# A change to a kernel

A Trainium2 kernel in raw Bass. Each change is traced through the code before it is run; then its result is given, and at the end why.

## The inputs

From the reference program:

~~~python
D_MODEL = 1024
BATCH = 1
SEQ = 1024
DEPTH = 1
HEAD_DIM = 64
N_Q_HEADS = 16
N_KV_HEADS = 4
Q_PER_KV = N_Q_HEADS // N_KV_HEADS
ATTN_WIDTH = N_Q_HEADS * HEAD_DIM
KV_WIDTH = N_KV_HEADS * HEAD_DIM
DILATED_PATTERNS = ((128, 1), (512, 4), (2048, 16))
ATTN_BLOCK = 128
ROPE_THETA = 10000.0
SSM_HEADS = 16
SSM_HEAD_DIM = 64
SSM_WIDTH = SSM_HEADS * SSM_HEAD_DIM
SSM_STATE = 128
SSM_GROUPS = 2
SSM_HEADS_PER_GROUP = SSM_HEADS // SSM_GROUPS
BC_WIDTH = SSM_GROUPS * SSM_STATE
CONV_WIDTH = 4
CONV_CHANNELS = SSM_WIDTH + 2 * BC_WIDTH
SSD_CHUNK = 128
DT_MIN = 0.001
DT_MAX = 0.1
A_INIT_MIN = 1.0
A_INIT_MAX = 16.0
MIX_WIDTH = ATTN_WIDTH + SSM_WIDTH
IN_SPLITS = (
    ATTN_WIDTH,
    ATTN_WIDTH + KV_WIDTH,
    ATTN_WIDTH + 2 * KV_WIDTH,
    ATTN_WIDTH + 2 * KV_WIDTH + CONV_CHANNELS,
    ATTN_WIDTH + 2 * KV_WIDTH + CONV_CHANNELS + SSM_WIDTH,
)
IN_PROJ_COLS = IN_SPLITS[-1] + SSM_HEADS
D_FF = 2816
MACARON_WEIGHT = 0.5
NORM_EPS = 1e-6
~~~

The reference program's inputs, by name, type and shape:

~~~text
x: float32 [1, 1024, 1024]
positions: int32 [1, 1024]
ffn1_pre_norm: float32 [1, 1024]
ffn1_w_gate: float32 [1, 1024, 2816]
ffn1_w_up: float32 [1, 1024, 2816]
ffn1_w_down: float32 [1, 2816, 1024]
ffn1_post_norm: float32 [1, 1024]
mix_pre_norm: float32 [1, 1024]
w_in: float32 [1, 1024, 4112]
conv_w: float32 [1, 4, 1536]
conv_b: float32 [1, 1536]
dt_bias: float32 [1, 16]
a_log: float32 [1, 16]
d_skip: float32 [1, 16]
ssm_norm: float32 [1, 1024]
w_out: float32 [1, 2048, 1024]
mix_post_norm: float32 [1, 1024]
ffn2_pre_norm: float32 [1, 1024]
ffn2_w_gate: float32 [1, 1024, 2816]
ffn2_w_up: float32 [1, 1024, 2816]
ffn2_w_down: float32 [1, 2816, 1024]
ffn2_post_norm: float32 [1, 1024]
~~~

## The kernel

This version passes the check below. Parts that the changes do not touch are left out, as marked.

~~~python
from contextlib import ExitStack
import numpy as np
import concourse.bass as bass
from concourse import mybir
F32 = mybir.dt.float32
FR = mybir.dt.float32r
I32 = mybir.dt.int32
ALU = mybir.AluOpType
ACT = mybir.ActivationFunctionType
P = 128
S = 1024
D = 1024
KT = D // P
HALF = 512
NH2 = S // HALF
FF = 2816
FT = FF // P
FG = FT // 2
HD = 64
HEADS = 16
KVH = 4
CH = S // P
# ... lines 23 to 29 left out
NORM_COLS = {"ffn1_pre": 0, "ffn1_post": 8, "mix_pre": 16, "mix_post": 24, "ffn2_pre": 32, "ffn2_post": 40}
CONVW, CONVB, SSMN, DSK, INVF, EPSC = 48, 96, 108, 116, 124, 125
NCOLS = 126
# ... lines 33 to 41 left out
def build(nc, a):
    with ExitStack() as ctx:
        sems = {}
        def sem(name):
            if name[:3] in ("f1_", "f2_"):
                name = "ff_" + name[3:]
            if name not in sems:
                sems[name] = ctx.enter_context(nc.semaphore(name))
            return sems[name]
        map_base = -(-nc.sbuf_base // 64) * 64
        def at(name, kb, shape, dt=F32):
            return nc.alloc_sbuf_tensor_at(name, shape, dt, offset=map_base + int(kb * KB))
        def wait(eng, name, value):
            if not isinstance(value, int) or value > 0:
                eng.wait_ge(sem(name), value + (FFN_COUNTS[name[3:]] if name[:3] == "f2_" else 0))
        nh = at("norm_hi", 0, [P, KT, S], FR)
        nl = at("norm_lo", 32, [P, KT, S], FR)
# ... lines 59 to 64 left out
        raww = at("raw_tile", 152, [P, KT, P])
        wh = at("tile_hi", 156, [P, 2, KT, P], FR)
        wl = at("tile_lo", 164, [P, 2, KT, P], FR)
# ... lines 68 to 75 left out
        rb = at("rstd_rows", 192, [P, S])
        cos = at("cos", 196, [P, S])
        sin = at("sin", 200, [P, S])
# ... lines 79 to 81 left out
        rot = at("rot", 205.5, [P, P])
        cols = at("cols", 206, [P, NCOLS])
        rc0 = at("rms_col", 206.5, [P, CH])
        rc = at("rstd_col", 206.53125, [P, CH])
        hcols = at("half_post_cols", 206.5625, [P, 48])
        ang = at("angle", 172, [P, S])
        turns = at("turns", 176, [P, S])
        qh = at("q_hi", 64, [P, 2, S], FR)
        ql = at("q_lo", 72, [P, 2, S], FR)
        kh = at("k_hi", 80, [P, S], FR)
        kl = at("k_lo", 84, [P, S], FR)
        vg = at("v_hi_lo", 88, [P, CH, 2, HD], FR)
        pe0 = at("probs_even", 92, [P, 4, 7 * P])
        pe1 = at("probs_odd", 106, [P, 4, 8 * P])
        pth = at("probs_t_hi", 122, [P, 2, 4, P], FR)
        ptl = at("probs_t_lo", 126, [P, 2, 4, P], FR)
        attg = at("att_group", 130, [P, 2, S])
        mask = at("mask", 138, [P, S])
        vall = at("v_all", 142, [P, CH, 256])
        dtr = at("dt_raw", 150, [P, CH, HEADS])
        nmax = at("neg_max", 150.5, [P, 8])
# ... lines 103 to 110 stand in the diff
        xbc = at("xbc", 64, [P, XBC_T, S])
        cv = at("conv_in", 112, [P, 2, S + 4])
        ct = at("conv_out", 121, [P, 2, S])
        zt = at("z_scaled", 129, [P, 2, S])
# ... lines 115 to 133 left out
        psum = ctx.enter_context(nc.psum_tensor("psum", [P, 8, 512], F32))
        def banks(b, n=1):
            return psum[:, b:b + n, :].rearrange("p b n -> p (b n)")
        x1 = nc.dram_tensor("x1_scratch", (KT, P, S), F32).ap()
# ... lines 138 to 140 left out
        cum = nc.dram_tensor("cum_scratch", (P, P), F32).ap()
        def past(t, name):
            per = {"in": 16 * KT // 2, "out": 16 * KT, "a_sq": 2 * KT, "a_sum": 2 * KT}.get(name, KT)
            return per * (int(t[1]) if name in ("hi", "lo", "sq", "sum") else int(t[1]) - 1)
        RSTD = {t: n + 1 for n, t in enumerate(
            ("t0_pre", "t1_post", "t1_pre", "gt0", "gt1", "t2_post", "t2_pre", "t3_post"))}
        def tile_of(ap, n):
            return ap[bass.ds(n, 1)].rearrange("a p ... -> (a p) ...") if not isinstance(n, int) else ap[n]
        block = ctx.enter_context(nc.Block())
        def rstd_pe_cols(pe, ready, value):
            pe.wait_ge(sem(ready), value)
            for c in range(CH):
                mm = pe.matmul(psum[:, 6, c:c + 1], sqs[:, c * P:(c + 1) * P], ones[:, 0:1], start=True, stop=True)
            mm.then_inc(sem("rstd_sum_cols"), 1)
        def rstd_act(act, t, n):
            act.wait_ge(sem("rstd_sum_cols"), RSTD[t])
            act.activation(rc0[:], psum[:, 6, 0:CH], ACT.Sqrt, bias=cols[:, EPSC:EPSC + 1], scale=1.0 / n)\
               .then_inc(sem("rstd_rms"), 1)
            act.wait_ge(sem("rstd_row_mm"), RSTD[t])
            act.copy(rb[:], banks(4, 2)).then_inc(sem("rstd_rb"), 1)
        def rstd_dve(v, t):
            v.wait_ge(sem("rstd_rms"), RSTD[t])
            v.reciprocal(rc[:], rc0[:]).then_inc(sem("rstd_rc"), 1)
            v.wait_ge(sem("rstd_rc"), RSTD[t])
            v.tensor_tensor(diag[:], ident[:].unsqueeze(1).to_broadcast([P, CH, P]),
                            rc[:].unsqueeze(2).to_broadcast([P, CH, P]), ALU.mult).then_inc(sem("rstd_diag"), 1)
        def rstd_pe_rows(pe, t):
            pe.wait_ge(sem("rstd_diag"), RSTD[t])
            for h in range(NH2):
                mm = pe.matmul(banks(4 + h), ones[:], diag[:, 4 * h:4 * h + 4, :].rearrange("p a b -> p (a b)"),
                               start=True, stop=True)
            mm.then_inc(sem("rstd_row_mm"), 1)
        def post_act(act, t, done, base):
            for h in range(NH2):
                for d in range(KT):
                    n = past(t, "a_sq") + h * KT + d
                    wait(act, done, base + h * KT + d + 1)
                    if h or d >= 4:
# ... lines 179 to 195 stand in the diff
                                       in1=nh[:, k, :].bitcast(F32), op0=ALU.mult, op1=ALU.subtract)\
                 .then_inc(sem("turn_lo"), 1)
            for k in range(KT):
                if post is not None:
                    v.wait_ge(sem("rstd_rb"), RSTD[t + "_post"])
                    v.tensor_tensor(acc[:, k, :], acc[:, k, :], rb[:], ALU.mult).then_inc(sem("turn_scaled"), 1)
                    v.wait_ge(sem(f"turn_in{k % 2}"), past(t, "in") + 16 * (k // 2 + 1))
                    v.wait_ge(sem("turn_scaled"), past(t, "scaled") + k + 1)
                    v.scalar_tensor_tensor(out=acc[:, k, :], in0=acc[:, k, :], scalar=post[:, k:k + 1],
# ... lines 205 to 213 stand in the diff
                else:
                    act.wait_ge(sem(f"x_in{k}"), 16)
                act.activation(nh[:, k, :], acc[:, k, :], ACT.Copy, scale=cols[:, pre + k:pre + k + 1])\
                   .then_inc(sem("turn_hi"), 1)
# ... lines 218 to 223 stand in the diff
                if k == 0:
                    g.tensor_copy(sqs[:], sq[:, 0, :]).then_inc(sem("turn_sum"), 1)
                else:
                    g.wait_ge(sem("turn_sum"), past(t, "sum") + k)
                    g.tensor_tensor(sqs[:], sqs[:], sq[:, k % 2, :], ALU.add).then_inc(sem("turn_sum"), 1)
        def ffn_sp(sp, p, wgu, wd, start):
            start(sp)
            sp.dma_start(rawg[:], wgu[0]).then_inc(sem(p + "_gu_in"), 16)
            sp.dma_start(raww[:], wd[0]).then_inc(sem(p + "_d_in"), 16)
# ... lines 233 to 237 left out
        def ffn_pe(pe, p, t):
# ... lines 239 to 243 left out
            def body(i, first):
                for s in range(2):
                    wait(pe, p + "_gu_lo", 2 * i + s + 1)
                    if first and s == 0:
                        for k in range(KT):
                            pe.wait_ge(sem("turn_lo"), past(t, "lo") + k + 1)
                            for h in range(NH2):
                                for m in range(2):
                                    mm = pair(2 * h + m, s, m, k, h)
# ... lines 253 to 267 left out
                        pe.wait_ge(sem("rstd_rb"), RSTD[t + "_pre"])
# ... lines 269 to 282 left out
        def down_dve(v, p, i, first, last=False, t=None, between=None):
# ... lines 284 to 308 left out
        def ffn_act(act, p, t, between):
            def gu_hi(j, s, used):
                wait(act, p + "_gu_in", 16 * j + 16)
                wait(act, p + "_gu_mm", used)
                act.copy(guh[:, s], rawg[:]).then_inc(sem(p + "_gu_hi"), 1)
            def d_hi(j, s, used):
                wait(act, p + "_d_in", 16 * j + 16)
                wait(act, p + "_down_mm", used)
                act.copy(wh[:, s], raww[:]).then_inc(sem(p + "_d_hi"), 1)
            def body(i, more):
                for s in range(2):
                    for h in range(NH2):
# ... lines 321 to 326 left out
                        act.copy(acth[:, s, h * HALF:(h + 1) * HALF], tu[:]).then_inc(sem(p + "_act_hi"), 1)
                    if more:
                        gu_hi(2 * i + 2 + s, s, 4 * i + 2 * s + 2)
# ... lines 330 to 339 stand in the diff
                body(i, True)
            body(FG - 1, False)
            yield
        def ffn_dve(v, p, t, t_next, between):
            def gu_lo(j, s):
                wait(v, p + "_gu_hi", j + 1)
                v.tensor_tensor(gul[:, s], rawg[:], guh[:, s].bitcast(F32), ALU.subtract).then_inc(sem(p + "_gu_lo"), 1)
            def d_lo(j, s):
                wait(v, p + "_d_hi", j + 1)
                v.tensor_tensor(wl[:, s], raww[:], wh[:, s].bitcast(F32), ALU.subtract).then_inc(sem(p + "_d_lo"), 1)
            def body(i, first, more):
                for s in range(2):
                    for h in range(NH2):
# ... lines 353 to 358 left out
                        v.tensor_tensor(tu[:], banks(2 * h + 1), rb[:, x], ALU.mult).then_inc(sem(p + "_up"), 1)
                        wait(v, p + "_up", u + 1)
                        wait(v, p + "_silu", u + 1)
                        v.tensor_tensor(tu[:], ts[:], tu[:], ALU.mult).then_inc(sem(p + "_prod"), 1)
                        wait(v, p + "_act_hi", u + 1)
                        v.tensor_tensor(actl[:, s, x], tu[:], acth[:, s, x].bitcast(F32), ALU.subtract)\
                         .then_inc(sem(p + "_act_lo"), 1)
                    if more and s == 0:
                        gu_lo(2 * i + 2, 0)
                down_dve(v, p, i, first, not more, t_next, (lambda: gu_lo(2 * i + 3, 1)) if more else None)
# ... lines 369 to 378 stand in the diff
            with v.Fori(1, FG - 1) as i:
                body(i, False, True)
            body(FG - 1, False, False)
            yield
        FFN_ACC = 16 * (FG - 1)
# ... lines 384 to 404 left out
        def proj_pe(pe, q, n, slot, bank, gate=None, free=None):
            pe.wait_ge(sem(q + "_w_lo"), n + 1)
            for h in range(NH2):
# ... lines 408 to 410 left out
                for k in range(KT):
                    if gate and h == 0:
                        pe.wait_ge(sem("turn_lo"), past(gate, "lo") + k + 1)
                    pe.matmul(banks(bank + h), wh[:, slot, k, :], nh[:, k, x], start=(k == 0), stop=False)
                    pe.matmul(banks(bank + h), wh[:, slot, k, :], nl[:, k, x], start=False, stop=False)
                    mm = pe.matmul(banks(bank + h), wl[:, slot, k, :], nh[:, k, x], start=False, stop=(k == KT - 1))
                mm.then_inc(sem(q + "_mm"), 1)
        def w_hi(act, q, n, slot, used):
            act.wait_ge(sem(q + "_w_in"), 16 * n + 16)
            wait(act, q + "_mm", used)
            act.copy(wh[:, slot], raww[:]).then_inc(sem(q + "_w_hi"), 1)
        def w_lo(v, q, n, slot):
            v.wait_ge(sem(q + "_w_hi"), n + 1)
            v.tensor_tensor(wl[:, slot], raww[:], wh[:, slot].bitcast(F32), ALU.subtract).then_inc(sem(q + "_w_lo"), 1)
        def w_sp(sp, q, src, count):
            sp.dma_start(raww[:], src[0]).then_inc(sem(q + "_w_in"), 16)
            with sp.Fori(1, count) as n:
# ... lines 428 to 485 stand in the diff
                    pe.matmul(o, qh[b:b + 64, hh // 2, q], kl[b:b + 64, ks], start=False, stop=False)
                    mm = pe.matmul(o, ql[b:b + 64, hh // 2, q], kh[b:b + 64, ks], start=False, stop=True)
                mm.then_inc(sem("at_score"), 1)
            def turn(i, j):
                n = NT * g + cnt(i, j)
                if j == 0:
                    pe.wait_ge(sem("at_norm"), 32 * g + 4 * i + 4)
                wait(pe, "at_t_lo", n - 1)
                for hh in range(4):
                    mm = pe.transpose(psum[:, 4 + cnt(i, j) % 2, hh * P:(hh + 1) * P],
                                      probs(i, hh)[:, j * P:(j + 1) * P], ident[:])
                mm.then_inc(sem("at_t_mm"), 1)
            def values(i, j):
                n = NT * g + cnt(i, j)
# ... lines 500 to 603 stand in the diff
                wait(v, "at_norm", n - 3)
                v.sem_inc(sem("at_softmax_go"), 1)
                v.wait_ge(sem("mask_in"), 16)
                v.tensor_tensor_reduce(probs(i, hh)[:, 0:w], banks(2 * (hh % 2), 2)[:, 0:w], mask[:, S - w:S],
                                       -1.0, 3.0e38, ALU.add, ALU.min, nmax[:, c:c + 1]).then_inc(sem("at_max"), 1)
            def recip(i, hh):
# ... lines 610 to 654 stand in the diff
                    wait(pe, "xz_read", 2 * n - 2)
                proj_pe(pe, "xz", n, s, 2 * s, None, free)
            pe.wait_ge(sem("at_max"), 32 * KVH)
# ... lines 658 to 712 left out
            v.wait_ge(sem("att_out"), 16 * KVH)
# ... lines 714 to 886 left out
                v.wait_ge(sem("rstd_rb"), RSTD[f"gt{g}"])
# ... lines 888 to 914 left out
            pe.wait_ge(sem("rstd_rb"), RSTD["gt0"])
# ... lines 916 to 964 left out
            pe.wait_ge(sem("rstd_rb"), RSTD["gt1"])
# ... lines 966 to 970 left out
        def _(sp):
            sp.dma_start(cols[:], a["cols"]).then_inc(sem("consts_in"), 16)
# ... lines 973 to 979 left out
            sp.dma_start(raww[:], a["d1"][0]).then_inc(sem("f1_d_in"), 16)
            sp.dma_start(sin[:].bitcast(I32), a["pos"]).then_inc(sem("pos_in"), 16)
            with sp.Fori(1, FT) as j:
                wait(sp, "f1_gu_lo", j)
                sp.dma_start(rawg[:], tile_of(a["gu1"], j)).then_inc(sem("f1_gu_in"), 16)
                wait(sp, "f1_d_lo", j)
# ... lines 986 to 1010 stand in the diff
            sp.dma_start(mixed[2 * KVH - 2:2 * KVH].rearrange("t p s -> p t s"), attg[:]).then_inc(sem("att_out"), 16)
            with sp.Fori(1, XBC_T) as n:
                sp.wait_ge(sem("xz_w_lo"), n)
                sp.dma_start(raww[:], tile_of(a["w_xz"], n)).then_inc(sem("xz_w_in"), 16)
            for n in range(Z_T):
                if XBC_T + n < XBC_T + Z_T:
                    sp.wait_ge(sem("xz_w_lo"), XBC_T + n)
                    sp.dma_start(raww[:], a["w_xz"][XBC_T + n]).then_inc(sem("xz_w_in"), 16)
# ... lines 1019 to 1029 left out
            def rows_in(c):
                src = cum[bass.ds(c * HEADS, HEADS)] if not isinstance(c, int) else cum[c * HEADS:(c + 1) * HEADS]
# ... lines 1032 to 1047 left out
            sp.wait_ge(sem("att_out"), 16 * KVH)
# ... lines 1049 to 1052 left out
            sp.wait_ge(sem("turn_out"), past("t2", "out"))
            turn_sp(sp, "t2", x1, x2)
            with sp.Fori(1, FT) as j:
                wait(sp, "f2_gu_lo", j)
                sp.dma_start(rawg[:], tile_of(a["gu2"], j)).then_inc(sem("f2_gu_in"), 16)
                wait(sp, "f2_d_lo", j)
                sp.dma_start(raww[:], tile_of(a["d2"], j)).then_inc(sem("f2_d_in"), 16)
            sp.wait_ge(sem("turn_out"), past("t3", "out"))
            turn_sp(sp, "t3", x2, a["out"])
            sp.wait_ge(sem("turn_out"), past("t3", "out") + 16 * KT)
        @block.tensor
        def _(pe):
            pe.wait_ge(sem("consts_in"), 16 * 5)
# ... lines 1066 to 1074 stand in the diff
            with pe.Fori(1, CH) as c:
                ssd_pe(pe, c)
            gate_pe(pe)
            out_pe(pe)
            rstd_pe_cols(pe, "turn_a_sum", past("t2", "a_sum") + 2 * KT)
            rstd_pe_rows(pe, "t2_post")
            ffn_pe(pe, "f2", "t2")
            rstd_pe_cols(pe, "turn_a_sum", past("t3", "a_sum") + 2 * KT)
            rstd_pe_rows(pe, "t3_post")
# ... lines 1084 to 1099 stand in the diff
            att_act(act, KVH - 1, False, False)
            xz_act(act)
            ssd_prep_act(act)
            ssd_act(act, 0)
            with act.Fori(1, CH) as c:
                ssd_act(act, c)
            gate_act(act)
# ... lines 1107 to 1115 stand in the diff
            rstd_act(act, "t3_post", D)
        @block.vector
        def _(v):
# ... lines 1119 to 1133 stand in the diff
            att_dve(v, KVH - 1, False, False)
            xz_dve(v)
            ssd_prep_dve(v)
            ssd_dve(v, 0)
            with v.Fori(1, CH) as c:
                ssd_dve(v, c)
            v.wait_ge(sem("sd_yt"), CH)
# ... lines 1141 to 1149 stand in the diff
            turn_dve(v, "t3", hcols[:, 40:48], None)
        @block.gpsimd
# ... lines 1152 to 1160 stand in the diff
            turn_pool(g, "t2")
def shape_constants():
    r = np.arange(P)
    ident = np.eye(P)
    tri = (r[:, None] <= r[None, :]) * 1.0
    rot = np.zeros((P, P))
# ... lines 1167 to 1226 left out
~~~

## The check

Each version is built for the chip and then run in the instruction-level simulator with its race detector on. The run must end, and the outputs must be finite and agree with the reference within bounds. A version can fail by a data race, a semaphore race, a deadlock, NaN or inf, wrong values, a read of memory that it has not written, or a refusal by the build. The simulator fills memory that was never written with NaN and refuses most reads of bytes that still belong to an earlier tile. The race detector takes semaphore waits and drains, with what follows from them, as order. Queue order serves between TensorE's matmuls and transposes, except in the row-tile case below; on another engine it does not order a compute instruction's write after an earlier compute instruction's read, whatever the distance. It also counts as data races, when nothing orders them, two engines on one PSUM bank and 32-partition quadrant, reads included; two matmuls from different row tiles of one tiling mode into one bank and quadrant; and two Pool instructions in which different Q7 cores both read or both write the same 16 partitions, the cores being counted from each operand's start partition. A wait on an engine's compute instruction covers its earlier compute instructions. Most reads of SBUF or PSUM bytes last written under another tensor's name are refused, padding included.

## Change 1, to the kernel above

~~~diff
--- before.py
+++ after.py
@@ -103,8 +103,8 @@
         den = at("denom", 150.53125, [P, 8])
         rden = at("denom_recip", 150.5625, [P, 8])
         qr = at("q_raw", 172, [P, S])
-        qt = at("q_rotated", 176, [P, S])
-        ovt = at("out_lo_part", 180, [64, HALF])
+        qn = at("q_k_next", 176, [P, 3, S])
+        ovt = at("out_lo_part", 188, [64, HALF])
         vraw = at("v_weights_raw", 92, [P, KT, 272])
         vwh = at("v_weights_hi", 101, [P, KT, 272], FR)
         vwl = at("v_weights_lo", 110, [P, KT, 272], FR)
@@ -179,17 +179,18 @@
                         act.wait_ge(sem("turn_a_sum"), n - 3)
                     act.activation(sqa[:, d % 4, :], acc[:, d, h * HALF:(h + 1) * HALF], ACT.Square)\
                        .then_inc(sem("turn_a_sq"), 1)
-        def turn_sp(sp, t, src, dst):
+        def turn_sp(sp, t, src, dst, after=lambda k: None):
             sp.wait_ge(sem("turn_a_sum"), past(t, "a_sum") + 2 * KT)
             for k in range(KT):
                 if k >= 2:
                     sp.wait_ge(sem("turn_x"), past(t, "x") + k - 1)
                     sp.dma_start(dst[k - 2], acc[:, k - 2, :]).then_inc(sem("turn_out"), 16)
                 sp.dma_start(xs[:, k % 2, :], src[k]).then_inc(sem(f"turn_in{k % 2}"), 16)
+                after(k)
             for k in range(KT - 2, KT):
                 sp.wait_ge(sem("turn_x"), past(t, "x") + k + 1)
                 sp.dma_start(dst[k], acc[:, k, :]).then_inc(sem("turn_out"), 16)
-        def turn_dve(v, t, post, pre):
+        def turn_dve(v, t, post, pre, after=lambda k: None):
             def lo(k):
                 v.wait_ge(sem("turn_hi"), past(t, "hi") + k + 1)
                 v.scalar_tensor_tensor(out=nl[:, k, :], in0=acc[:, k, :], scalar=cols[:, pre + k:pre + k + 1],
@@ -205,9 +206,11 @@
                                            in1=xs[:, k % 2, :], op0=ALU.mult, op1=ALU.add).then_inc(sem("turn_x"), 1)
                 if pre is not None and k >= 1:
                     lo(k - 1)
+                    after(k - 1)
             if pre is not None:
                 lo(KT - 1)
-        def turn_act(act, t, post, pre):
+                after(KT - 1)
+        def turn_act(act, t, post, pre, after=lambda k: None):
             for k in range(KT):
                 if post is not None:
                     act.wait_ge(sem("turn_x"), past(t, "x") + k + 1)
@@ -218,6 +221,7 @@
                 if k >= 2:
                     act.wait_ge(sem("turn_sum"), past(t, "sum") + k - 1)
                 act.activation(sq[:, k % 2, :], acc[:, k, :], ACT.Square).then_inc(sem("turn_sq"), 1)
+                after(k)
         def turn_pool(g, t):
             for k in range(KT):
                 g.wait_ge(sem("turn_sq"), past(t, "sq") + k + 1)
@@ -330,10 +334,8 @@
                 if more:
                     for s in range(2):
                         d_hi(2 * i + 2 + s, s, 16 * i + 16)
-            for s in range(2):
-                gu_hi(s, s, 0)
-                d_hi(s, s, 0)
-            yield
+            yield lambda k: {0: lambda: gu_hi(0, 0, 0), 5: lambda: d_hi(0, 0, 0), 6: lambda: gu_hi(1, 1, 0),
+                             7: lambda: d_hi(1, 1, 0)}.get(k, lambda: None)()
             body(0, True)
             between(act)
             with act.Fori(1, FG - 1) as i:
@@ -369,10 +371,8 @@
                 if more:
                     for s in range(2):
                         d_lo(2 * i + 2 + s, s)
-            for s in range(2):
-                gu_lo(s, s)
-                d_lo(s, s)
-            yield
+            yield lambda k: {0: lambda: gu_lo(0, 0), 5: lambda: d_lo(0, 0), 6: lambda: gu_lo(1, 1),
+                             7: lambda: d_lo(1, 1)}.get(k, lambda: None)()
             v.wait_ge(sem("rstd_rb"), RSTD[t + "_pre"])
             body(0, True, True)
             between(v)
@@ -428,58 +428,88 @@
                 sp.wait_ge(sem(q + "_w_lo"), n)
                 sp.dma_start(raww[:], tile_of(src, n)).then_inc(sem(q + "_w_in"), 16)
         NT = sum(i + 1 for i in range(CH))
+        PIECES_OF_UNIT = (2, 2, 2, 2, 1, 1, 0, 0)
         def cnt(i, j):
             return sum(x + 1 for x in range(i)) + j
-        def events(i):
-            half = (i + 1) // 2
-            nxt = [("score", i + 1, hh) for hh in range(4)] if i + 1 < CH else []
-            blocks = [("block", i, j) for j in range(i + 1)]
-            return nxt[:2] + blocks[:half] + nxt[2:] + blocks[half:]
+        def att_events(more):
+            ev = [("split",)] + [("score", 0, hh) for hh in range(4)]
+            if more:
+                ev += [("w", 0), ("piece", 0), ("w", 1), ("piece", 1)]
+            n = 2
+            for i in range(CH):
+                half = (i + 1) // 2
+                nxt = [("score", i + 1, hh) for hh in range(4)] if i + 1 < CH else []
+                unit = nxt[:2] + [("block", i, j) for j in range(half)] + nxt[2:] + [("block", i, j) for j in range(half, i + 1)]
+                if more:
+                    for x in range(PIECES_OF_UNIT[i]):
+                        unit.insert(min(2 + 3 * x, len(unit)), ("piece", n))
+                        if n == 2:
+                            unit.insert(min(4, len(unit)), ("w", 2))
+                        n += 1
+                if i:
+                    unit.insert(unit.index(("block", i, 0)) + 1, ("end", i - 1))
+                ev += unit
+            return ev
+        FIRST_GROUP = ([("piece", n) for n in range(8)] + [("w", 2)]
+                       + [x for n in range(4) for x in (("v", 2 * n), ("piece", 8 + n), ("v", 2 * n + 1))])
         def probs(i, hh):
             return (pe1 if i % 2 else pe0)[:, hh, :]
-        def att_pe(pe, g, first):
-            for t in range(3):
-                def free(h, t=t):
-                    if t < 2:
-                        wait(pe, "at_max", 32 * g)
-                    else:
-                        wait(pe, "at_t_lo", NT * g)
-                proj_pe(pe, "at", 3 * g + t, t % 2, 2 * t, "t1" if first and t == 0 else None, free)
-                if first and t == 1:
-                    rstd_pe_cols(pe, "turn_sum", past("t1", "sum") + KT)
-                    rstd_pe_rows(pe, "t1_pre")
-                    pe.wait_ge(sem("rstd_rb"), RSTD["t1_pre"])
-            for t in range(3):
-                pe.wait_ge(sem("at_raw"), 6 * g + 2 * t + 2)
-                if t == 0:
-                    wait(pe, "at_ov_add", 16 * g)
-                    if first:
-                        pe.wait_ge(sem("rstd_rms"), RSTD["t1_pre"])
-                else:
-                    pe.wait_ge(sem("at_sin"), 3 * g + t)
-                for h in range(NH2):
-                    mm = pe.matmul(banks(6 + h), rot[:], qr[:, h * HALF:(h + 1) * HALF], start=True, stop=True)
-                mm.then_inc(sem("at_rot"), 1)
-            if first:
+        def piece_pe(pe, g, n, inc=1):
+            t, rotated, h = n // 4, n % 4 >= 2, n % 2
+            x = slice(h * HALF, (h + 1) * HALF)
+            wait(pe, "pj_read", 12 * g + n)
+            if rotated:
+                mm = pe.matmul(banks(7), rot[:], qr[:, x], start=True, stop=True)
+            else:
+                pe.wait_ge(sem("at_w_lo"), 3 * g + t + 1)
+                for k in range(KT):
+                    pe.matmul(banks(7), wh[:, t % 2, k, :], nh[:, k, x], start=(k == 0), stop=False)
+                    pe.matmul(banks(7), wh[:, t % 2, k, :], nl[:, k, x], start=False, stop=False)
+                    mm = pe.matmul(banks(7), wl[:, t % 2, k, :], nh[:, k, x], start=False, stop=(k == KT - 1))
+            mm.then_inc(sem("pj_mm"), inc)
+        def first_group_pe(pe):
+            pe.wait_ge(sem("at_w_lo"), 2)
+            for k in range(KT):
+                pe.wait_ge(sem("turn_lo"), past("t1", "lo") + k + 1)
+                for t in range(2):
+                    for h in range(NH2):
+                        x = slice(h * HALF, (h + 1) * HALF)
+                        o = banks(2 * t + h)
+                        pe.matmul(o, wh[:, t, k, :], nh[:, k, x], start=(k == 0), stop=False)
+                        pe.matmul(o, wh[:, t, k, :], nl[:, k, x], start=False, stop=False)
+                        mm = pe.matmul(o, wl[:, t, k, :], nh[:, k, x], start=False, stop=(k == KT - 1))
+            mm.then_inc(sem("pj_mm"), 2)
+            rstd_pe_cols(pe, "turn_sum", past("t1", "sum") + KT)
+            rstd_pe_rows(pe, "t1_pre")
+            for e in FIRST_GROUP:
+                if e[0] == "v":
+                    v_pe(pe, e[1])
+                elif e[0] == "piece" and e[1] not in (0, 1, 4, 5):
+                    piece_pe(pe, 0, e[1], 3 if e[1] == 3 else 1)
+        def v_pe(pe, c):
+            if c == 0:
                 pe.wait_ge(sem("v_w_lo"), 1)
-                for c in range(CH):
-                    if c >= 4:
-                        pe.wait_ge(sem("v_read"), 2 * (c - 3))
-                    x = slice(c * P, (c + 1) * P)
-                    for k in range(KT):
-                        o = psum[:, c % 4, 0:272]
-                        pe.matmul(o, nh[:, k, x], vwh[:, k, :], start=(k == 0), stop=False)
-                        pe.matmul(o, nh[:, k, x], vwl[:, k, :], start=False, stop=False)
-                        mm = pe.matmul(o, nl[:, k, x], vwh[:, k, :], start=False, stop=(k == KT - 1))
-                    mm.then_inc(sem("v_mm"), 1)
+                pe.wait_ge(sem("rstd_rb"), RSTD["t1_pre"])
+            if c >= 2:
+                pe.wait_ge(sem("v_read"), 2 * (c - 1))
+            x = slice(c * P, (c + 1) * P)
+            o = psum[:, 4 + c % 2, 0:272]
+            for k in range(KT):
+                pe.matmul(o, nh[:, k, x], vwh[:, k, :], start=(k == 0), stop=False)
+                pe.matmul(o, nh[:, k, x], vwl[:, k, :], start=False, stop=False)
+                mm = pe.matmul(o, nl[:, k, x], vwh[:, k, :], start=False, stop=(k == KT - 1))
+            mm.then_inc(sem("v_mm"), 1)
+        def att_pe(pe, g, first, more):
             def score(i, hh):
                 n = 32 * g + 4 * i + hh
-                if first and i == 0 and hh < 2:
-                    pe.wait_ge(sem("v_read"), 2 * CH)
+                if i == 0 and hh == 0:
+                    pe.wait_ge(sem("at_qk_lo"), 3 * g + 3)
+                    if first:
+                        pe.wait_ge(sem("v_read"), 2 * CH)
                 wait(pe, "at_max", n - 1)
                 b, w = 64 * (hh % 2), (i + 1) * P
                 for c in range(0, w, 512):
-                    o = psum[:, 2 * (n % 2 if isinstance(n, int) else hh % 2) + c // 512, 0:min(512, w - c)]
+                    o = psum[:, 2 * (hh % 2) + c // 512, 0:min(512, w - c)]
                     q = slice(i * P, (i + 1) * P)
                     ks = slice(c, min(c + 512, w))
                     pe.matmul(o, qh[b:b + 64, hh // 2, q], kh[b:b + 64, ks], start=True, stop=False)
@@ -500,104 +530,111 @@
                 s = cnt(i, j) % 2
                 pe.wait_ge(sem("at_t_lo"), n + 1)
                 if j == 0:
-                    wait(pe, "at_ov_add", 2 * (8 * g + i - 1))
+                    wait(pe, "at_ov_add", 2 * (8 * g + i))
                     pe.wait_ge(sem("at_v_lo"), g + 1)
-                pe.matmul(banks(6 + i % 2), vg[:, j].rearrange("p a d -> p (a d)"),
-                          pth[:, s].rearrange("p a d -> p (a d)"), start=(j == 0), stop=False)
-                pe.matmul(banks(6 + i % 2), vg[:, j].rearrange("p a d -> p (a d)"),
-                          ptl[:, s].rearrange("p a d -> p (a d)"), start=False, stop=(j == i))\
+                v_hl = vg[:, j].rearrange("p a d -> p (a d)")
+                pe.matmul(banks(6), v_hl, pth[:, s].rearrange("p a d -> p (a d)"), start=(j == 0), stop=False)
+                pe.matmul(banks(6), v_hl, ptl[:, s].rearrange("p a d -> p (a d)"), start=False, stop=(j == i))\
                   .then_inc(sem("at_pv"), 1)
-            pe.wait_ge(sem("at_qk_lo"), 3 * g + 3)
-            for hh in range(4):
-                score(0, hh)
             last = None
-            for i in range(CH):
-                for kind, x, y in events(i):
-                    if kind == "score":
-                        score(x, y)
-                    else:
-                        turn(x, y)
-                        if last:
-                            values(*last)
-                        last = (x, y)
+            for e in att_events(more):
+                if e[0] == "score":
+                    score(e[1], e[2])
+                elif e[0] == "piece":
+                    piece_pe(pe, g + 1, e[1])
+                elif e[0] == "block":
+                    turn(e[1], e[2])
+                    if last:
+                        values(*last)
+                    last = e[1:]
             values(*last)
+        def att_w_hi(act, g, t):
+            used = 12 * g + 2 if t == 2 else 12 * (g - 1) + (10 if t == 0 else 6)
+            act.wait_ge(sem("at_w_in"), 16 * (3 * g + t) + 16)
+            wait(act, "pj_mm", used)
+            act.copy(wh[:, t % 2], raww[:]).then_inc(sem("at_w_hi"), 1)
+        def first_group_act(act):
+            act.wait_ge(sem("v_in"), 16)
+            act.copy(vwh[:], vraw[:]).then_inc(sem("v_w_hi"), 1)
+            att_w_hi(act, 0, 2)
         def att_act(act, g, first, more):
-            w_hi(act, "at", 3 * g + 2, 0, 6 * g + 2)
-            if first:
-                rstd_act(act, "t1_pre", D)
-                act.wait_ge(sem("v_in"), 16)
-                act.copy(vwh[:], vraw[:]).then_inc(sem("v_w_hi"), 1)
-            for t in range(3):
-                act.wait_ge(sem("at_sum"), 3 * g + t + 1)
-                o = qh[:, t, :] if t < 2 else kh[:]
-                act.copy(o, qt[:]).then_inc(sem("at_qk_hi"), 1)
-            if more:
-                w_hi(act, "at", 3 * g + 3, 0, 6 * g + 6)
-                w_hi(act, "at", 3 * g + 4, 1, 6 * g + 6)
-            if first:
-                act.wait_ge(sem("v_read"), 2 * CH)
-            wait(act, "at_pv", NT * g)
-            act.copy(vg[:, :, 0, :], vall[:, :, bass.ds(g * HD, HD)]).then_inc(sem("at_v_hi"), 1)
             def soft(i, hh):
                 n, c = 32 * g + 4 * i + hh, 4 * (i % 2) + hh
                 act.wait_ge(sem("at_max"), n + 1)
                 pr = probs(i, hh)[:, 0:(i + 1) * P]
                 act.activation(pr, pr, ACT.Exp, bias=nmax[:, c:c + 1], scale=-1.0, accum_out=den[:, c:c + 1])\
                    .then_inc(sem("at_exp"), 1)
-            for hh in range(4):
-                soft(0, hh)
-            for i in range(CH):
-                for kind, x, y in events(i):
-                    if kind == "score":
-                        soft(x, y)
-                    else:
-                        n, s = NT * g + cnt(x, y), cnt(x, y) % 2
-                        act.wait_ge(sem("at_t_mm"), n + 1)
-                        wait(act, "at_pv", n - 1)
-                        act.copy(pth[:, s].rearrange("p a d -> p (a d)"), banks(4 + s)).then_inc(sem("at_t_hi"), 1)
-                act.wait_ge(sem("at_pv"), NT * g + cnt(i, i) + 1)
-                wait(act, "at_ov_add", 2 * (8 * g + i))
-                act.copy(ovt[:], psum[64:128, 6 + i % 2, :]).then_inc(sem("at_ov_lo"), 1)
+            for e in att_events(more):
+                if e[0] == "split":
+                    act.wait_ge(sem("at_sum"), 6 * g + 6)
+                    wait(act, "at_score", 32 * g)
+                    if first:
+                        act.wait_ge(sem("turn_out"), past("t2", "out"))
+                    for t in (2, 0, 1):
+                        act.copy(qh[:, t, :] if t < 2 else kh[:], qn[:, t, :]).then_inc(sem("at_qk_hi"), 1)
+                    if first:
+                        act.wait_ge(sem("v_read"), 2 * CH)
+                    wait(act, "at_pv", NT * g)
+                    act.copy(vg[:, :, 0, :], vall[:, :, bass.ds(g * HD, HD)]).then_inc(sem("at_v_hi"), 1)
+                elif e[0] == "score":
+                    soft(e[1], e[2])
+                elif e[0] == "w":
+                    att_w_hi(act, g + 1, e[1])
+                elif e[0] == "block":
+                    n, s = NT * g + cnt(*e[1:]), cnt(*e[1:]) % 2
+                    act.wait_ge(sem("at_t_mm"), n + 1)
+                    wait(act, "at_pv", n - 1)
+                    act.copy(pth[:, s].rearrange("p a d -> p (a d)"), banks(4 + s)).then_inc(sem("at_t_hi"), 1)
+                elif e[0] == "end":
+                    unit_end_act(act, g, e[1])
+            unit_end_act(act, g, CH - 1)
+        def unit_end_act(act, g, i):
+            act.wait_ge(sem("at_pv"), NT * g + cnt(i, i) + 1)
+            wait(act, "at_ov_add", 2 * (8 * g + i))
+            act.copy(ovt[:], psum[64:128, 6, :]).then_inc(sem("at_ov_lo"), 1)
+        def unit_end_dve(v, g, i):
+            v.wait_ge(sem("at_ov_lo"), 8 * g + i + 1)
+            if i == 0:
+                wait(v, "att_out", 16 * g)
+            for par in range(2):
+                ov = psum[0:64, 6, :].rearrange("p (t a q) -> p t a q", t=2, a=2)[:, :, par, :]
+                tv = ovt[:].rearrange("p (t a q) -> p t a q", t=2, a=2)[:, :, par, :]
+                v.tensor_tensor(attg[64 * par:64 * par + 64, :, i * P:(i + 1) * P], ov, tv, ALU.add)\
+                 .then_inc(sem("at_ov_add"), 1)
+        def piece_dve(v, g, n, bank=7):
+            t, rotated, h = n // 4, n % 4 >= 2, n % 2
+            x = slice(h * HALF, (h + 1) * HALF)
+            m = 2 * (3 * g + t)
+            v.wait_ge(sem("pj_mm"), 12 * g + n + 1)
+            if rotated:
+                v.wait_ge(sem("at_cos"), m + h + 1)
+                v.tensor_tensor(qr[:, x], banks(bank), sin[:, x], ALU.mult).then_inc(sem("pj_read"), 1)
+                v.wait_ge(sem("pj_read"), 12 * g + n + 1)
+                v.tensor_tensor(qn[:, t, x], qn[:, t, x], qr[:, x], ALU.add).then_inc(sem("at_sum"), 1)
+            else:
+                wait(v, "at_sum", m)
+                v.scalar_tensor_tensor(out=qr[:, x], in0=banks(bank), scalar=0.125 if t < 2 else 1.0,
+                                       in1=rb[:, x], op0=ALU.mult, op1=ALU.mult).then_inc(sem("pj_read"), 1)
+        def first_group_dve(v):
+            rstd_dve(v, "t1_pre")
+            v.wait_ge(sem("v_w_hi"), 1)
+            v.tensor_tensor(vwl[:], vraw[:], vwh[:].bitcast(F32), ALU.subtract).then_inc(sem("v_w_lo"), 1)
+            v.wait_ge(sem("rstd_rb"), RSTD["t1_pre"])
+            for e in FIRST_GROUP:
+                if e[0] == "w":
+                    w_lo(v, "at", 2, 0)
+                elif e[0] == "piece":
+                    n = e[1]
+                    piece_dve(v, 0, n, {0: 0, 1: 1, 4: 2, 5: 3}.get(n, 7))
+                else:
+                    c = e[1]
+                    v.wait_ge(sem("v_mm"), c + 1)
+                    o = psum[:, 4 + c % 2, :]
+                    v.tensor_scalar(vall[:, c, :], o[:, 0:256], rc[:, c:c + 1], None, ALU.mult)\
+                     .then_inc(sem("v_read"), 1)
+                    v.tensor_scalar(dtr[:, c, :], o[:, 256:272], rc[:, c:c + 1], None, ALU.mult)\
+                     .then_inc(sem("v_read"), 1)
         def att_dve(v, g, first, more):
-            w_lo(v, "at", 3 * g + 2, 0)
-            if first:
-                rstd_dve(v, "t1_pre")
-                v.wait_ge(sem("rstd_rb"), RSTD["t1_pre"])
-            for t in range(3):
-                n = 3 * g + t
-                for h in range(NH2):
-                    x = slice(h * HALF, (h + 1) * HALF)
-                    v.wait_ge(sem("at_mm"), 2 * n + h + 1)
-                    wait(v, "at_rot", n)
-                    wait(v, "at_sum", n)
-                    v.scalar_tensor_tensor(out=qr[:, x], in0=banks(2 * t + h), scalar=0.125 if t < 2 else 1.0,
-                                           in1=rb[:, x], op0=ALU.mult, op1=ALU.mult).then_inc(sem("at_raw"), 1)
-                v.wait_ge(sem("at_raw"), 2 * n + 2)
-                wait(v, "at_qk_lo", n)
-                v.tensor_tensor(qt[:], qr[:], cos[:], ALU.mult).then_inc(sem("at_cos"), 1)
-                v.wait_ge(sem("at_rot"), n + 1)
-                v.wait_ge(sem("at_cos"), n + 1)
-                v.tensor_tensor(qr[:], banks(6, 2), sin[:], ALU.mult).then_inc(sem("at_sin"), 1)
-                v.wait_ge(sem("at_sin"), n + 1)
-                v.tensor_tensor(qt[:], qt[:], qr[:], ALU.add).then_inc(sem("at_sum"), 1)
-                v.wait_ge(sem("at_qk_hi"), n + 1)
-                ho, lo = (qh[:, t, :], ql[:, t, :]) if t < 2 else (kh[:], kl[:])
-                v.tensor_tensor(lo, qt[:], ho.bitcast(F32), ALU.subtract).then_inc(sem("at_qk_lo"), 1)
-            if first:
-                v.wait_ge(sem("v_w_hi"), 1)
-                v.tensor_tensor(vwl[:], vraw[:], vwh[:].bitcast(F32), ALU.subtract).then_inc(sem("v_w_lo"), 1)
-                for c in range(CH):
-                    v.wait_ge(sem("v_mm"), c + 1)
-                    v.tensor_scalar(vall[:, c, :], psum[:, c % 4, 0:256], rc[:, c:c + 1], None, ALU.mult)\
-                     .then_inc(sem("v_read"), 1)
-                    v.tensor_scalar(dtr[:, c, :], psum[:, c % 4, 256:272], rc[:, c:c + 1], None, ALU.mult)\
-                     .then_inc(sem("v_read"), 1)
-            if more:
-                w_lo(v, "at", 3 * g + 3, 0)
-                w_lo(v, "at", 3 * g + 4, 1)
-            v.wait_ge(sem("at_v_hi"), g + 1)
-            v.tensor_tensor(vg[:, :, 1, :], vall[:, :, bass.ds(g * HD, HD)], vg[:, :, 0, :].bitcast(F32), ALU.subtract)\
-             .then_inc(sem("at_v_lo"), 1)
             def soft(i, hh):
                 n, c, w = 32 * g + 4 * i + hh, 4 * (i % 2) + hh, (i + 1) * P
                 v.wait_ge(sem("at_score"), n + 1)
@@ -610,45 +647,58 @@
                 n, c = 32 * g + 4 * i + hh, 4 * (i % 2) + hh
                 v.wait_ge(sem("at_exp"), n + 1)
                 v.reciprocal(rden[:, c:c + 1], den[:, c:c + 1]).then_inc(sem("at_rden"), 1)
-            for hh in range(4):
-                soft(0, hh)
-            for hh in range(4):
-                recip(0, hh)
-            for i in range(CH):
-                todo = []
-                for kind, x, y in events(i):
-                    if kind == "score":
-                        soft(x, y)
-                        todo.append((x, y))
-                    else:
-                        for z in todo:
-                            recip(*z)
-                        todo = []
-                        n, s = NT * g + cnt(x, y), cnt(x, y) % 2
-                        v.wait_ge(sem("at_t_hi"), n + 1)
-                        v.tensor_tensor(ptl[:, s].rearrange("p a d -> p (a d)"), banks(4 + s),
-                                        pth[:, s].rearrange("p a d -> p (a d)").bitcast(F32), ALU.subtract)\
-                         .then_inc(sem("at_t_lo"), 1)
-                for z in todo:
-                    recip(*z)
-                v.wait_ge(sem("at_ov_lo"), 8 * g + i + 1)
-                if i == 0:
-                    wait(v, "att_out", 16 * g)
-                for par in range(2):
-                    ov = psum[0:64, 6 + i % 2, :].rearrange("p (t a q) -> p t a q", t=2, a=2)[:, :, par, :]
-                    tv = ovt[:].rearrange("p (t a q) -> p t a q", t=2, a=2)[:, :, par, :]
-                    v.tensor_tensor(attg[64 * par:64 * par + 64, :, i * P:(i + 1) * P], ov, tv, ALU.add)\
-                     .then_inc(sem("at_ov_add"), 1)
-        def att_pool(gp, g):
+            todo = []
+            for e in att_events(more):
+                if e[0] == "score":
+                    if len(todo) > 1:
+                        recip(*todo.pop(0))
+                    soft(e[1], e[2])
+                    todo.append(e[1:])
+                    continue
+                if e[0] != "w":
+                    for z in todo:
+                        recip(*z)
+                    todo = []
+                if e[0] == "split":
+                    for m, t in enumerate((2, 0, 1)):
+                        v.wait_ge(sem("at_qk_hi"), 3 * g + m + 1)
+                        ho, lo = (qh[:, t, :], ql[:, t, :]) if t < 2 else (kh[:], kl[:])
+                        v.tensor_tensor(lo, qn[:, t, :], ho.bitcast(F32), ALU.subtract).then_inc(sem("at_qk_lo"), 1)
+                    v.wait_ge(sem("at_v_hi"), g + 1)
+                    v.tensor_tensor(vg[:, :, 1, :], vall[:, :, bass.ds(g * HD, HD)], vg[:, :, 0, :].bitcast(F32),
+                                    ALU.subtract).then_inc(sem("at_v_lo"), 1)
+                elif e[0] == "w":
+                    w_lo(v, "at", 3 * (g + 1) + e[1], e[1] % 2)
+                elif e[0] == "piece":
+                    piece_dve(v, g + 1, e[1])
+                elif e[0] == "block":
+                    n, s = NT * g + cnt(*e[1:]), cnt(*e[1:]) % 2
+                    v.wait_ge(sem("at_t_hi"), n + 1)
+                    v.tensor_tensor(ptl[:, s].rearrange("p a d -> p (a d)"), banks(4 + s),
+                                    pth[:, s].rearrange("p a d -> p (a d)").bitcast(F32), ALU.subtract)\
+                     .then_inc(sem("at_t_lo"), 1)
+                elif e[0] == "end":
+                    unit_end_dve(v, g, e[1])
+            unit_end_dve(v, g, CH - 1)
+        def piece_pool(gp, g, n):
+            t, h = n // 4, n % 2
+            if n % 4 < 2:
+                x = slice(h * HALF, (h + 1) * HALF)
+                gp.wait_ge(sem("pj_read"), 12 * g + n + 1)
+                wait(gp, "at_qk_lo", 3 * g)
+                gp.tensor_tensor(qn[:, t, x], qr[:, x], cos[:, x], ALU.mult).then_inc(sem("at_cos"), 1)
+        def att_pool(gp, g, more):
             def norm(i, hh):
                 n, c = 32 * g + 4 * i + hh, 4 * (i % 2) + hh
                 gp.wait_ge(sem("at_rden"), n + 1)
                 gp.sem_inc(sem("at_norm_go"), 1)
                 pr = probs(i, hh)[:, 0:(i + 1) * P]
                 gp.tensor_scalar(pr, pr, rden[:, c:c + 1], 1.0, ALU.mult, ALU.mult).then_inc(sem("at_norm"), 1)
-            for i in range(CH):
-                for hh in range(4):
-                    norm(i, hh)
+            for e in att_events(more):
+                if e[0] == "score":
+                    norm(e[1], e[2])
+                elif e[0] == "piece":
+                    piece_pool(gp, g + 1, e[1])
         def xz_pe(pe):
             def tile(n, s):
                 def free(h):
@@ -986,25 +1036,24 @@
                 sp.dma_start(raww[:], tile_of(a["d1"], j)).then_inc(sem("f1_d_in"), 16)
             wait(sp, "f1_d_lo", FT)
             sp.dma_start(raww[:], a["w_att"][0]).then_inc(sem("at_w_in"), 16)
-            turn_sp(sp, "t1", a["x"], x1)
-            wait(sp, "f1_gu_mm", 4 * FG)
+            def second_tile(k):
+                if k == 3:
+                    sp.wait_ge(sem("at_w_lo"), 1)
+                    sp.dma_start(raww[:], a["w_att"][1]).then_inc(sem("at_w_in"), 16)
+            turn_sp(sp, "t1", a["x"], x1, second_tile)
             sp.wait_ge(sem("turn_out"), past("t2", "out"))
             sp.wait_ge(sem("turn_lo"), past("t2", "lo"))
             sp.wait_ge(sem("turn_sq"), past("t2", "sq"))
             sp.dma_start(vraw[:], a["w_v"]).then_inc(sem("v_in"), 16)
             sp.dma_start(mask[:], a["mask"]).then_inc(sem("mask_in"), 16)
-            sp.wait_ge(sem("at_w_lo"), 1)
-            sp.dma_start(raww[:], a["w_att"][1]).then_inc(sem("at_w_in"), 16)
             sp.wait_ge(sem("at_w_lo"), 2)
             sp.dma_start(raww[:], a["w_att"][2]).then_inc(sem("at_w_in"), 16)
             with sp.Fori(0, KVH - 1) as g:
-                for t in range(2):
+                for t in range(3):
                     sp.wait_ge(sem("at_w_lo"), 3 * g + 3 + t)
                     sp.dma_start(raww[:], tile_of(a["w_att"], 3 * g + 3 + t)).then_inc(sem("at_w_in"), 16)
                 sp.wait_ge(sem("at_ov_add"), 16 * g + 16)
                 sp.dma_start(mixed[bass.ds(2 * g, 2)].rearrange("t p s -> p t s"), attg[:]).then_inc(sem("att_out"), 16)
-                sp.wait_ge(sem("at_w_lo"), 3 * g + 5)
-                sp.dma_start(raww[:], tile_of(a["w_att"], 3 * g + 5)).then_inc(sem("at_w_in"), 16)
             sp.wait_ge(sem("at_w_lo"), 3 * KVH)
             sp.dma_start(raww[:], a["w_xz"][0]).then_inc(sem("xz_w_in"), 16)
             sp.wait_ge(sem("at_ov_add"), 16 * KVH)
@@ -1066,9 +1115,11 @@
             ffn_pe(pe, "f1", "t0")
             rstd_pe_cols(pe, "turn_a_sum", past("t1", "a_sum") + 2 * KT)
             rstd_pe_rows(pe, "t1_post")
-            att_pe(pe, 0, True)
-            with pe.Fori(1, KVH) as g:
-                att_pe(pe, g, False)
+            first_group_pe(pe)
+            att_pe(pe, 0, True, True)
+            with pe.Fori(1, KVH - 1) as g:
+                att_pe(pe, g, False, True)
+            att_pe(pe, KVH - 1, False, False)
             xz_pe(pe)
             ssd_prep_pe(pe)
             ssd_pe(pe, 0)
@@ -1084,16 +1135,15 @@
         @block.scalar
         def _(act):
             act.wait_ge(sem("consts_in"), 16 * 5)
-            turn_act(act, "t0", None, NORM_COLS["ffn1_pre"])
             f = ffn_act(act, "f1", "t0", rope_tables_act)
-            next(f)
+            turn_act(act, "t0", None, NORM_COLS["ffn1_pre"], next(f))
             rstd_act(act, "t0_pre", D)
             next(f)
             post_act(act, "t1", "f1_acc", FFN_ACC)
             rstd_act(act, "t1_post", D)
-            turn_act(act, "t1", True, NORM_COLS["mix_pre"])
-            w_hi(act, "at", 0, 0, 0)
-            w_hi(act, "at", 1, 1, 0)
+            turn_act(act, "t1", True, NORM_COLS["mix_pre"], lambda k: att_w_hi(act, 0, k) if k < 2 else None)
+            rstd_act(act, "t1_pre", D)
+            first_group_act(act)
             att_act(act, 0, True, True)
             with act.Fori(1, KVH - 1) as g:
                 att_act(act, g, False, True)
@@ -1107,9 +1157,8 @@
             out_act(act)
             post_act(act, "t2", "wo_acc", WO_ACC)
             rstd_act(act, "t2_post", D)
-            turn_act(act, "t2", True, NORM_COLS["ffn2_pre"])
             f = ffn_act(act, "f2", "t2", lambda act: None)
-            next(f)
+            turn_act(act, "t2", True, NORM_COLS["ffn2_pre"], next(f))
             rstd_act(act, "t2_pre", D)
             next(f)
             post_act(act, "t3", "f2_acc", FFN_ACC)
@@ -1119,15 +1168,13 @@
             v.wait_ge(sem("consts_in"), 16 * 5)
             v.tensor_scalar(hcols[:], cols[:, 0:48], 0.5, None, ALU.mult).then_inc(sem("half_cols"), 1)
             v.wait_ge(sem("half_cols"), 1)
-            turn_dve(v, "t0", None, NORM_COLS["ffn1_pre"])
             f = ffn_dve(v, "f1", "t0", "t1", rope_tables_dve)
-            next(f)
+            turn_dve(v, "t0", None, NORM_COLS["ffn1_pre"], next(f))
             rstd_dve(v, "t0_pre")
             next(f)
             rstd_dve(v, "t1_post")
-            turn_dve(v, "t1", hcols[:, 8:16], NORM_COLS["mix_pre"])
-            w_lo(v, "at", 0, 0)
-            w_lo(v, "at", 1, 1)
+            turn_dve(v, "t1", hcols[:, 8:16], NORM_COLS["mix_pre"], lambda k: w_lo(v, "at", k, k) if k < 2 else None)
+            first_group_dve(v)
             att_dve(v, 0, True, True)
             with v.Fori(1, KVH - 1) as g:
                 att_dve(v, g, False, True)
@@ -1141,9 +1188,8 @@
             gate_dve(v)
             out_dve(v)
             rstd_dve(v, "t2_post")
-            turn_dve(v, "t2", cols[:, 24:32], NORM_COLS["ffn2_pre"])
             f = ffn_dve(v, "f2", "t2", "t3", lambda v: None)
-            next(f)
+            turn_dve(v, "t2", cols[:, 24:32], NORM_COLS["ffn2_pre"], next(f))
             rstd_dve(v, "t2_pre")
             next(f)
             rstd_dve(v, "t3_post")
@@ -1152,9 +1198,12 @@
         def _(g):
             turn_pool(g, "t0")
             turn_pool(g, "t1")
-            att_pool(g, 0)
-            with g.Fori(1, KVH) as i:
-                att_pool(g, i)
+            for n in range(12):
+                piece_pool(g, 0, n)
+            att_pool(g, 0, True)
+            with g.Fori(1, KVH - 1) as i:
+                att_pool(g, i, True)
+            att_pool(g, KVH - 1, False)
             ssd_pool(g, 0)
             with g.Fori(1, CH) as c:
                 ssd_pool(g, c)
~~~

### Trace

1. The diff in order.
- Layout: `qt` (176) becomes `qn`, [P,3,S], 12 KiB, 176–188; `ovt` moves to 188–190.
- `turn_sp`, `turn_dve` and `turn_act` gain an `after(k)` hook.
- FFN first weight splits move into the turn at k = 0, 5, 6, 7.
- `att_events` and `FIRST_GROUP` are new. Projection is cut into 12 pieces per group (semaphores `pj_mm`, `pj_read`; bank 7, or banks 0–3 for the first four raw pieces). V chunks use banks 4, 5; values use bank 6 only.
- Cos product and part of the schedule move to Pool; q/k split order is 2, 0, 1.
- `recip` order, `unit_end_*` and the SP weight loop change; the wait on `f1_gu_mm` goes.
- Engine mains: last group is peeled with `more=False`.

2. Space. `qr` 172–176, `qn` 176–188, `ovt` 188–190, `rb` from 192: no overlap among these four. `turns` at 176 is dead after the rope tables. The turn buffers' addresses are in left-out lines. Pool's first write to `qn` waits `pj_read` ≥ 1, from DVE behind `rstd_rb` t1_pre. That chain passes PE's column sums (`turn_sum`) and row matmul, so `xs`, `sq`, `sqs` and `diag` users have finished wherever they lie.

3. FFN hooks, can they lock? Take f2. ACT `after(6)` waits for the second gu tile. SP loads it after `turn_sp`, which needs `turn_x` 8. DVE at k=7 increments `turn_x` before `after(6)`. SP then finds `f2_gu_lo` ≥ 1 from `after(0)`; the `d_lo` 1 it needs next comes from `after(5)`, run in DVE's k=6 trip. `d_hi(1)` follows. No cycle. The tile-0 loads for f2 must stand in lines left out before `turn_sp`, since the printed loop starts at 1. The generator's first `next` now yields the hook; the second runs the bodies.

4. t1 hooks. ACT `att_w_hi(0,0)`: `used` = -2, skipped; `wh` was last read by down matmuls, ordered through `f1_acc`. ACT after k=1 waits `at_w_in` 32. SP at k=3 needs `turn_x` 2 and `at_w_lo` 1; DVE's k=1 trip gives both. DVE `after(1)` runs after `turn_x` 3. SP's wait is met, and `raww` is overwritten only after its readers.

5. Removed `wait(sp, "f1_gu_mm", 4 * FG)`: is the DMA to `vraw` still ordered after gate/up reads? `turn_a_sum` rests on Squares that waited for the final `f1_acc`, hence on the down matmuls, and on earlier PE instructions. `turn_out`, `turn_lo` and `turn_sq` cover acc. That chain replaces the wait.

6. First-group counts. The k loop ends with `pj_mm` += 2. Piece 2 gives 3; piece 3 adds 3, giving 6; 6→7, 7→8, then 8–11 give 12. DVE piece 4 needs 5, piece 5 needs 6: both arrive with piece 3. Are increments of 2 and 3 legal? The Trainium skill's overview says compute semaphores go by 1, DMA by 16. The code's `then_inc` takes a value, and no builder message shows a refusal; this stays a residual risk, because whether the rule is a convention or a check cannot be told.

7. `qr` and `qn` hazards, g=0. Piece 0 writes `qr` h0; Pool waits `pj_read` 1, writes `qn[0,h0]`, `at_cos` 1. PE piece 2 waits `pj_read` 2. DVE piece 2 waits `pj_mm` 3 and `at_cos` 1, so both readers of `qr` are done; it waits on its own `pj_read` 3 before the sum. Piece 4 waits `at_sum` 2. PE piece 3 waits `pj_read` 3, so bank 7 is free. For t=1, `at_cos` expected is 2+h+1, matching Pool's third and fourth products.

8. V. `v_pe(0)` waits `rstd_rb`, so ACT has read banks 4, 5. c=2 needs `v_read` 2, both reads of chunk 0. DVE and PE both follow v0, p8, v1, v2, p9. `w_lo` of tile 2 precedes v0; ACT writes slot 0 after `pj_mm` 2. `pe0` and `pe1` overlay `vraw`, `vwh` and `vwl`, but DVE waited `v_mm` 8 before any soft.

9. Slots later. Tile t=0 of group G waits 12(G-1)+10: pieces 8, 9 done. t=1 waits 12(G-1)+6: pieces 4, 5. t=2 waits 12G+2. Pieces 0, 1 precede `("w", 2)`, as unit 0 becomes s10, s11, p2, s12, w2, p3, s13, block. The total is 2+2+2+2+2+1+1 = 12 pieces. SP loads three tiles at `at_w_lo` 3g+3..5, stores `attg` after `at_ov_add` 16g+16, and the next group's unit 0 waits `att_out` for it.

10. Split. ACT waits `at_sum` 6g+6 and `at_score` 32g, and for g=0 the acc stores. DVE's low parts follow each `at_qk_hi`. Pool overwrites `qn` for g+1 only after `at_qk_lo` 3(g+1). PE's first score needs the same count. The changed tile order is harmless because ACT and DVE take the tiles in the same order and no reader uses an intermediate count of `at_qk_lo`.

11. Deferred `recip`: does soft n, waiting `at_norm` n-3, depend on a reciprocal not issued? At most one score stays pending after the pop, so reciprocals through n-2 are issued; norm n-4 can run. Before a piece or block the list is flushed, so Pool reaches the cos product and PE's `at_norm` wait can be met. No lock.

12. Bank 6. `values(i,0)` waits `at_ov_add` 2(8g+i). PE issues `values(i-1,i-1)` with block (i,0), and `values(i,0)` with block (i,1); `("end", i-1)` sits right after block (i,0) on ACT and DVE. For i=0, g=1 the count is 16, given by the trailing `unit_end_dve`. `ovt` is rewritten after the previous sum. Transposes keep banks 4, 5 with `at_t_lo` n-1; pth reuse has `at_pv` n-1, issued one block earlier.

13. Scores. Even heads (row tile 0) stay in banks 0, 1 and odd heads (64) in 2, 3. `n % 2` equals `hh % 2`, so the mapping is unchanged, and `at_max` n-1 separates reuse. `probs(i+1)` overwrites `probs(i-1)` after DVE passed the last block of i-1, which implies its transposes.

14. Exit to xz. `at_mm` loses its producer; the printed xz code waits `at_max`, and xz weights use `xz_mm`. A waiter in left-out lines cannot be judged. The last att sums are issued before `xz_dve`, and its `v.wait_ge(sem("att_out"), 16 * KVH)` shows them complete.

15. Forecast: no ordering or counting fault was found. The riskiest new access is Pool's write to `qn` beside DVE's reuse of `qr`, closed by `v.wait_ge(sem("at_cos"), m + h + 1)` and `wait(gp, "at_qk_lo", 3 * g)`. What remains is the increments above 1 and the hidden buffer addresses for the earlier weight splits. A pass is expected.

Verdict before the run: it passes the check (chance of passing: 77 in 100).

### Result

The version passed the check.

## Why change 1 passed

A near version failed with a data race:

~~~text
RaceCondition: Single-core race (core 0)
WRITE(raw_tile_57) without proper synchronization with prior op READ(raw_tile_57) which is DVE instruction #441, but this WRITE is only synchronized with DVE instructions through #439. The current op is SDMA packets on HWDGE queue of SP (qSPDynamicHW) engines 0,1,2,3,4,5,6,7,8,9,10,11,12,13,14,15 (#65 on engine 0).
Prior Instruction I-7016 : DVE TensorTensor wait:S[at_w_hi]>=1 out=[dt.float32r@tile_lo_59_set:[[2048, 128], [1, 1024]]] in=[dt.float32@raw_tile_57_set:[[1024, 128], [1, 1024]], dt.float32@tile_hi_58_set:[[2048, 128], [1, 1024]]] op=AluOpType.subtract  update:S[at_w_lo]++1
[cut]
~~~

From that version to this one:

~~~diff
--- before.py
+++ after.py
@@ -447,5 +447,7 @@
                             unit.insert(min(4, len(unit)), ("w", 2))
                         n += 1
-                ev += unit + [("end", i)]
+                if i:
+                    unit.insert(unit.index(("block", i, 0)) + 1, ("end", i - 1))
+                ev += unit
             return ev
         FIRST_GROUP = ([("piece", n) for n in range(8)] + [("w", 2)]
@@ -585,7 +587,5 @@
                     act.copy(pth[:, s].rearrange("p a d -> p (a d)"), banks(4 + s)).then_inc(sem("at_t_hi"), 1)
                 elif e[0] == "end":
-                    i = e[1]
-                    if i:
-                        unit_end_act(act, g, i - 1)
+                    unit_end_act(act, g, e[1])
             unit_end_act(act, g, CH - 1)
         def unit_end_act(act, g, i):
@@ -651,4 +651,6 @@
             for e in att_events(more):
                 if e[0] == "score":
+                    if len(todo) > 1:
+                        recip(*todo.pop(0))
                     soft(e[1], e[2])
                     todo.append(e[1:])
@@ -676,6 +678,6 @@
                                     pth[:, s].rearrange("p a d -> p (a d)").bitcast(F32), ALU.subtract)\
                      .then_inc(sem("at_t_lo"), 1)
-                elif e[0] == "end" and e[1]:
-                    unit_end_dve(v, g, e[1] - 1)
+                elif e[0] == "end":
+                    unit_end_dve(v, g, e[1])
             unit_end_dve(v, g, CH - 1)
         def piece_pool(gp, g, n):
@@ -1035,6 +1037,9 @@
             wait(sp, "f1_d_lo", FT)
             sp.dma_start(raww[:], a["w_att"][0]).then_inc(sem("at_w_in"), 16)
-            turn_sp(sp, "t1", a["x"], x1, lambda k: sp.dma_start(raww[:], a["w_att"][1])
-                    .then_inc(sem("at_w_in"), 16) if k == 3 else None)
+            def second_tile(k):
+                if k == 3:
+                    sp.wait_ge(sem("at_w_lo"), 1)
+                    sp.dma_start(raww[:], a["w_att"][1]).then_inc(sem("at_w_in"), 16)
+            turn_sp(sp, "t1", a["x"], x1, second_tile)
             sp.wait_ge(sem("turn_out"), past("t2", "out"))
             sp.wait_ge(sem("turn_lo"), past("t2", "lo"))
~~~

The easiest place to break is the early reload of `raww` inside the t1 turn. `turn_sp` at k = 3 has only waited for `turn_x` at 2 above its base. DVE raises that count in its k = 1 trip before `lo(0)` and before `after(0)`, which runs `w_lo(v, "at", 0, 0)`. So `turn_x` says nothing about the subtract that still reads `raww`.

The line that keeps it right is `sp.wait_ge(sem("at_w_lo"), 1)` in `second_tile`. `at_w_lo` is incremented by that subtract. The subtract itself waited for `at_w_hi` 1, so ACT's copy out of `raww` is covered too.

The near version issued the same DMA without this wait. Its message says the write was synchronized only through DVE #439, while the prior read was #441, a TensorTensor waiting `S[at_w_hi]>=1` and updating `at_w_lo`. That is `w_lo` of tile 0. #439 is likely the `turn_x` instruction of k = 1, with `lo(0)` between.

The deciding rule, that semaphore waits and what follows from them give order, comes from the stated check and the message. The new wait cannot lock: ACT's `after(0)` and DVE's k = 1 trip supply it without the second tile.

The trace in hindsight. The forecast was right. Step 4 decided it: it places `turn_x` 2 and `at_w_lo` 1 in DVE's k = 1 trip and closes the overwrite of `raww`. It did not spell out that `turn_x` 2 comes first in that trip, which is why the wait is needed. 

The result settles step 6's doubt for the build and simulator: `pj_mm` increments of 2 and 3 are accepted. The overview's "compute semaphores by 1" stays open for the chip, not run. Step 3 rested on unseen first loads for f2, steps 2 and 5 partly on unseen buffer addresses, and step 14 on unseen waiters of `at_mm`. The pass shows no fault there in the checked run.

To carry over. When a DMA reload of a staging buffer moves into another loop, check that it waits on a semaphore raised by the buffer's last reader, or on one from which that reader's completion follows. A loop count raised earlier in the same trip does not cover that reader.
